# A change to a kernel

A Trainium2 kernel in raw Bass. Each change is traced through the code before it is run; then its result is given, and at the end why.

## The inputs

From the reference program:

~~~python
D_MODEL = 1024
BATCH = 1
SEQ = 512
DEPTH = 1
DEC_BATCH = 8
DEC_SEQ = 1
PAST_LEN = 2048
PAGE_SIZE = 128
HEAD_DIM = D_MODEL // 16
NSA_HEADS = 8
NSA_KV_HEADS = 2
NSA_GROUP = NSA_HEADS // NSA_KV_HEADS
MLSTM_HEADS = 4
POOL_GROUPS = 4
NSA_W = NSA_HEADS * HEAD_DIM
KV_W = NSA_KV_HEADS * HEAD_DIM
MLSTM_W = MLSTM_HEADS * HEAD_DIM
POOL_W = POOL_GROUPS * HEAD_DIM
MIX_W = NSA_W + MLSTM_W + POOL_W
IN_SPLITS = (NSA_W, 6 * KV_W, 3 * NSA_HEADS, 3 * MLSTM_W, 2 * MLSTM_HEADS, MLSTM_W, POOL_W)
IN_W = NSA_W + 6 * KV_W + 3 * NSA_HEADS + 3 * MLSTM_W + 2 * MLSTM_HEADS + MLSTM_W + POOL_W
CMP_STRIDE = 16
CMP_LEN = 2 * CMP_STRIDE
SLC_BLOCK = 64
SLC_RATIO = SLC_BLOCK // CMP_STRIDE
N_SEL = 16
WINDOW = 512
Q_BLOCK = 128
MLSTM_CHUNK = 64
POOL_WINDOWS = (2, 4, 8, 16)
POOL_STATE = 15
D_FF = 2816
FFN_CONV = 3
RMS_EPS = 1e-6
NEG = -1e30
FORCE = 1e6
kernel_name = 'hybrid_nsa_mlstm_pool_decoder_step'
~~~

The reference program's inputs, by name, type and shape:

~~~text
x_prompt: float32 [1, 512, 1024]
x_sample: float32 [8, 1, 1024]
cache_k: float32 [1, 160, 128, 2, 2, 64]
cache_v: float32 [1, 160, 128, 2, 2, 64]
cache_win_k: float32 [1, 8, 512, 2, 64]
cache_win_v: float32 [1, 8, 512, 2, 64]
state_mlstm_C: float32 [1, 8, 4, 64, 64]
state_mlstm_n: float32 [1, 8, 4, 64]
state_mlstm_m: float32 [1, 8, 4]
state_pool: float32 [1, 8, 15, 256]
state_ffn_conv: float32 [1, 8, 2, 5632]
page_table: int32 [8, 16]
c_prompt: float32 [1, 1024]
c_sample: float32 [8, 1024]
norm1_g: float32 [1, 1024]
norm2_g: float32 [1, 1024]
ada_w: float32 [1, 1024, 6144]
ada_b: float32 [1, 6144]
w_in: float32 [1, 1024, 2592]
nsa_cmp_pos: float32 [1, 2, 32, 64]
nsa_cmp_w: float32 [1, 2, 64, 64]
nsa_cmp_b: float32 [1, 2, 64]
mlstm_gate_b: float32 [1, 8]
pool_w: float32 [1, 4, 64, 64]
pool_scale: float32 [1, 256]
w_out: float32 [1, 1024, 1024]
ffn_w_up: float32 [1, 1024, 5632]
ffn_conv_w: float32 [1, 3, 5632]
ffn_conv_b: float32 [1, 5632]
ffn_w_down: float32 [1, 2816, 1024]
final_g: float32 [1024]
~~~

## The kernel

This version passes the check below. Parts that the changes do not touch are left out, as marked.

~~~python
from contextlib import ExitStack
import numpy as np
import concourse.bass as bass
from concourse import mybir
F32 = mybir.dt.float32
F32R = mybir.dt.float32r
I32 = mybir.dt.int32
ALU = mybir.AluOpType
ACT = mybir.ActivationFunctionType
AX = mybir.AxisListType.X
P = 128
D = 1024
KD = D // P
S = 512
NB = 8
T = S + NB
ST = S // P
HD = 64
G = 4
NH = 8
PAGE = 128
NPG = 16
NPHYS = 160
HALF = NPG // 2
NCB = 127
NCP = S // 16 - 1
NSB = 33
# ... lines 28 to 30 left out
SCALE = HD ** -0.5
NEG = -1e30
# ... lines 33 to 50 left out
PAR, NPAR = _layout([("g1", 8), ("g2", 8), ("gf", 8), ("ada_b", 48), ("conv_w", 132), ("conv_b", 44), ("pool_s", 2),
                     ("wpos", 64), ("bk", 1), ("gate_b", 1), ("igb", 1), ("fgb", 1), ("c", 72),
                     ("cw", 256), ("bv", 128), ("pw", 256), ("mn", 64), ("mm", 1)])
CON, NCON = _layout([("ident", 128), ("ones", 128), ("mean", 128), ("cq", 128), ("ct", 128), ("cadd", 124), ("cmul", 124),
                     ("rw", 2), ("rcnt", 32), ("grp", 64), ("newm", 8)])
HOT = 4 * P
# ... lines 57 to 74 left out
def places():
    out = []
    for g in range(NSLOT):
# ... lines 78 to 80 left out
        elif g >= NMAIN:
            out.append(("early", g - NMAIN))
        elif N_A <= g < len(PART1) and turn >= RAW:
            out.append(("extra", turn - RAW))
        elif N_A <= g < len(PART1):
            out.append(("raw", (N_A + turn) % RAW))
        else:
            out.append(("raw", g % RAW))
    return out
TOKEN_ITEMS = [n for n, (kind, t, _) in enumerate(PART1) if kind == "in" and t >= N_FM]
# ... lines 91 to 97 stand in the diff
        out.append(("lin", n))
        out += pend
        pend = [("turn", n)] if kind == "ada" else []
        if n - N_A in soft:
            out.append(("soft", soft[n - N_A]))
# ... lines 103 to 115 left out
def trunk_kernel(nc, xT, wst, par_d, con_d, hot_d, ltri_d, pt_d, cacheA, cacheV, winK, winV, mC, mst, plst, ffst,
                 o_y, o_fm, o_vn, o_st, o_snv, o_wk, o_wv, o_C, o_m, o_pool, o_sC, o_sn, o_sm, o_spool, o_ffp, o_ffs):
    with ExitStack() as ctx:
# ... lines 119 to 123 left out
        arena = sb("arena", [P, 30210])
        def at(name, col, shape, dt=F32):
            return nc.alloc_sbuf_tensor_at(name, shape, dt, offset=base + 4 * col)
        mix = arena[:, 0:4160].rearrange("p (k n) -> p k n", k=KD)
# ... lines 128 to 135 left out
        vpages = big[:, 17 * T:17 * T + 2 * NPG * P].rearrange("p (s j n) -> p s j n", s=2, j=NPG)
# ... lines 137 to 152 left out
        sall = sb("sall", [64, NPG * P + NB])
        scm = sb("scm", [64, P])
# ... lines 155 to 166 left out
        sn, gN, cout, smr, cst = lay(27464, [1152, 96, 260, 214, 1024])
# ... lines 168 to 170 left out
        KEEP = 4160
        ctmp, kN, wj, dt_, wk, hN, r36, mro, hot = lay(KEEP, [1024, 1024, 1280, 1024, 256, 1024, 512, 512, HOT])
        mrow = arena[:, KEEP + 7168:KEEP + 8192].rearrange("p (a n) -> p a n", a=2)
        kN = kN.rearrange("p (t i n) -> p t i n", t=2, i=ST)
        dt_ = dt_.rearrange("p (a n) -> p a n", a=2)
# ... lines 176 to 188 left out
        swin, ptS = lay(12480 + 17 * T + NB * S, [520, (NPG + ST + 3) * 64])
        rank, simp, sel = lay(0, [NSB * NSB, 136, 4 * 34])
# ... lines 191 to 216 left out
        mv = sb("mv", [P, 32])
        qc = sb("qc", [P, 16])
# ... lines 219 to 221 left out
        sg = sb("sg", [64, 4])
        ssx = sb("ssx", [64, 16])
        ps = ctx.enter_context(nc.psum_tensor("ps", [P, 8, 512], F32))
        def con_(name, a=0, b=None, rows=P):
            at, n = CON[name]
            return con[0:rows, at + a:at + (n if b is None else b)]
        def par_(name, a=0, b=None, lo=0, hi=P):
            at, n = PAR[name]
            return par[lo:hi, at + a:at + (n if b is None else b)]
# ... lines 231 to 250 left out
        rec_landed = sem("rec_landed")
# ... lines 252 to 264 left out
        cmp_scored, cmp_evac, sst_moved = sem("cmp_scored"), sem("cmp_evac"), sem("sst_moved")
# ... lines 266 to 270 left out
        bc_evac = sem("bc_evac")
        bc_done, mscore_done, dmask_done, dt_done, w_done = (sem("bc_done"), sem("mscore_done"), sem("dmask_done"),
                                                             sem("dt_done"), sem("w_done"))
        num_done, num_evac, hT_done, emo_ready, mmix_ready = (sem("num_done"), sem("num_evac"), sem("hT_done"),
                                                              sem("emo_ready"), sem("mmix_ready"))
        rows_moved, saz_ready, sln_ready, sexp_in, sexp_ready, srec_ready = (
            sem("rows_moved"), sem("saz_ready"), sem("sln_ready"), sem("sexp_in"), sem("sexp_ready"), sem("srec_ready"))
# ... lines 278 to 284 left out
        snew_done, wsc_done, wsc_evac, sgate_moved, sg_exp = (sem("snew_done"), sem("wsc_done"), sem("wsc_evac"),
                                                                       sem("sgate_moved"), sem("sg_exp"))
        w_moved = [sem(f"w_moved{i}") for i in range(4)]
        sx_in, sx_out, imp_in, imp_done, sp_ready, spT_done, spT_evac = (
            sem("sx_in"), sem("sx_out"), sem("imp_in"), sem("imp_done"), sem("sp_ready"), sem("spT_done"), sem("spT_evac"))
# ... lines 290 to 292 left out
        dve_step, pool_step = sem("dve_step"), sem("pool_step")
# ... lines 294 to 311 left out
        def windows_moved(eng):
            for done in w_moved:
                eng.wait_ge(done, 16 * NB // 4)
# ... lines 315 to 321 left out
        def _(sp):
# ... lines 323 to 360 left out
            sp.dma_start(cst[:, :], mC).then_inc(rec_landed, 16)
            sp.dma_start(zs[:, :, :, 0:15], plst).then_inc(rec_landed, 16)
            for b in range(NB):
                sp.dma_start(sg[b * 8:b * 8 + 8, 0:3], sn[b:b + 1, 768 + 64:768 + 88].rearrange("p (h r) -> p h r", h=8))\
                  .then_inc(sgate_moved, 16)
            for e in range(4):
                for hh in range(4):
                    r = slice(e * 32 + hh * 8, e * 32 + hh * 8 + 8)
                    sp.dma_start(smr[r, 0:128].rearrange("p (t d) -> p t d", t=2),
                                 sn[0:8, 0:512].rearrange("p (t h d) -> p t h d", t=2, h=4)[:, :, hh, :]).then_inc(rows_moved, 16)
                    sp.dma_start(smr[r, 128:144], sn[0:8, 512 + hh * 64 + e * 16:512 + hh * 64 + e * 16 + 16])\
                      .then_inc(rows_moved, 16)
                    sp.dma_start(smr[r, 144:146], sn[0:8, 768 + hh:768 + hh + 33:32], allow_slow_non_contiguous=True)\
                      .then_inc(rows_moved, 16)
# ... lines 375 to 391 left out
            sp.wait_ge(mmix_ready, 1)
            sp.dma_start(o_C, cout[0:HD, :, :]).then_inc(state_out, 16)
            sp.dma_start(o_m, mout[0:4, 0:1]).then_inc(state_out, 16)
            sp.wait_ge(sx_in, 3)
# ... lines 396 to 402 left out
            sp.dma_start(o_sC, cst[:, :]).then_inc(state_out, 16)
            sp.dma_start(o_sn, smr[0:32, 146:210]).then_inc(state_out, 16)
            sp.dma_start(o_sm, mv[0:32, 3:4]).then_inc(state_out, 16)
# ... lines 406 to 445 left out
        def _(pool):
            G = nc.gpsimd
# ... lines 448 to 461 left out
            def link(ins):
                chain[0] += 1
                ins.then_inc(pool_step, 1)
                pool.wait_ge(pool_step, chain[0])
# ... lines 466 to 496 left out
            for i, g in enumerate(SPLIT):
                if i == N_IN:
                    pool.wait_ge(con_landed, 16)
                    pool.wait_ge(rec_landed, 32)
                    pool.wait_ge(mmix_ready, 1)
# ... lines 502 to 506 left out
                nc.gpsimd.tensor_tensor(wR[:, i % 2, 1, :, :], raw[:, g % RAW, :, :], wR[:, i % 2, 0, :, :].bitcast(F32),
                                        ALU.subtract).then_inc(lo_ready, 1)
        @block.tensor
        def _(pe):
            mm = nc.tensor.matmul
            def norm_sum(k):
                pe.wait_ge(sq_ready, k + 1)
                mm(ps[:, 4, 0:TH], con_("mean"), sq[:, k % 2, 0:TH], start=(k == 0), stop=(k == KD - 1))
                mm(ps[:, 5, 0:TH], con_("mean"), sq[:, k % 2, TH:T], start=(k == 0), stop=(k == KD - 1)).then_inc(sq_used, 1)
            def norm_total(n):
                pe.wait_ge(sum_ready, n * (KD - 1))
                mm(ps[:, 4, 0:TH], con_("mean"), rstd[:, 0:TH], start=True, stop=True)
                mm(ps[:, 5, 0:TH], con_("mean"), rstd[:, TH:T], start=True, stop=True).then_inc(total_done, 1)
            PASSES = [(0, 0), (0, 1), (1, 0)]
            def product(n):
# ... lines 522 to 529 left out
                for j in range(chunks):
# ... lines 531 to 541 left out
                    for q, (wp, hp) in enumerate(PASSES):
                        for half in range(2):
                            last = mm(ps[:, a + half, 0:TH], wR[:, i % 2, wp, k, :], src[:, hp, j, half * TH:(half + 1) * TH],
# ... lines 545 to 547 left out
                    elif j == chunks - 1:
# ... lines 549 to 555 left out
            def step(ev):
# ... lines 557 to 568 left out
                elif ev[0] == "turn":
# ... lines 570 to 575 left out
                elif ev[0] == "tokens":
# ... lines 577 to 582 left out
                elif ev[0] == "slc":
                    _, b, s = ev
                    pe.wait_ge(cache_landed[s], 16 * HALF * (b + 1))
                    pe.wait_ge(qs_ready, 1)
                    if count["slc"]:
                        pe.wait_ge(slc_evac, count["slc"])
                    count["slc"] += 1
                    for j in range(2):
# ... lines 591 to 599 stand in the diff
                    for c in range(NPG):
                        nc.tensor.transpose(ps[:, 4 + c // 8, (c % 8) * 64:(c % 8 + 1) * 64], sall[:, c * P:(c + 1) * P],
                                            ident[0:64, 0:64])
                    for c in range(ST):
                        nc.tensor.transpose(ps[:, 6, c * 64:(c + 1) * 64], swin[0:64, c * P:(c + 1) * P], ident[0:64, 0:64])
                    nc.tensor.transpose(ps[0:NCB, 7, 0:64], scm[:, 0:NCB], ident[0:64, 0:64])
                    nc.tensor.transpose(ps[0:NB, 7, 64:128], sall[:, NPG * P:NPG * P + NB], ident[0:64, 0:64])
                    nc.tensor.transpose(ps[0:NB, 7, 128:192], swin[0:64, S:S + NB], ident[0:64, 0:64]).then_inc(spT_done, 1)
                elif ev[0] == "blocks":
# ... lines 609 to 613 left out
                    mm(ps[:, 4, 0:NCB], par_("cw", 0, P), pooled[:, 0, 0:NCB], start=True, stop=True)
                    mm(ps[0:NCB, 5, 0:P], pooled[:, 1, 0:NCB], par_("cw", P, 2 * P), start=True, stop=False)
                    mm(ps[0:NCB, 5, 0:P], con_("ones", 0, NCB, 1), par_("bv", hi=1), start=False, stop=True)\
                        .then_inc(blocks_done, 1)
                elif ev[0] == "cmp":
                    b = ev[1]
                    pe.wait_ge(blocks_evac, b + 1)
                    mm(ps[0:NH, 4, 0:NCB], qs[:, b, :], kct[:, 0:NCB], start=True, stop=True).then_inc(cmp_scored, 1)
# ... lines 622 to 640 left out
            mm(ps[:, 6, 0:NCP], par_("cw", 0, P), pooled[:, 0, 0:NCP], start=True, stop=True)
            mm(ps[0:NCP, 6, P:2 * P], pooled[:, 1, 0:NCP], par_("cw", P, 2 * P), start=True, stop=False)
            mm(ps[0:NCP, 6, P:2 * P], con_("ones", 0, NCP, 1), par_("bv", hi=1), start=False, stop=True).then_inc(blocks_done, 1)
            def window_scores(b):
# ... lines 645 to 648 left out
                mm(ps[0:NH, 2, :], qs[:, b, :], kwin[:, b, :], start=True, stop=True).then_inc(wsc_done, 1)
            pe.wait_ge(sn_evac, 1)
            pe.wait_ge(blocks_evac, NB + 1)
            for c in range(4 * ST):
# ... lines 653 to 656 left out
                last = mm(ps[:, r // 2, at:at + 2 * NCP], pT[:, r, i * P:(i + 1) * P], kct[:, 64:64 + 2 * NCP],
# ... lines 658 to 668 left out
            mm(ps[0:64, 6, 384:384 + NB], qs[:, :, :], sT[:, T_KS, :], start=True, stop=True)
            mm(ps[0:64, 6, 384 + NB:384 + 2 * NB], qs[:, :, :], sT[:, T_KW, :], start=True, stop=True).then_inc(snew_done, 1)
            def row_broadcast(hh):
                if hh:
                    pe.wait_ge(bc_evac, hh)
                mm(ps[:, 7, :], hot[0:4, hh * P:(hh + 1) * P], mro[0:4, :], start=True, stop=True).then_inc(bc_done, 1)
            def head_sums(hh, part):
# ... lines 676 to 679 left out
                for i in ((0, 1), (2,), (3,), ())[part]:
                    for j in range(i + 1):
                        at = OFF[j] + (i - j) * P
                        mm(ps[:, 6, i * 65:i * 65 + 65], wj[hh % 2][:, at:at + P], vm[:, j, hh, :], start=(j == 0), stop=(j == i))
                if part == 3:
                    for j in range(ST):
                        last = mm(ps[0:HD, 3, hh * 65:hh * 65 + 65], wk[hh % 2][:, j, :], vm[:, j, hh, :], start=(j == 0),
# ... lines 687 to 690 left out
            for q in range(21):
                if q < 16:
                    hh, j = q // 4, q % 4
                    rows, t = hr[hh % 2], hh // 2
                    if q >= 2:
                        pe.wait_ge(w_done, q - 1)
                    mm(ps[:, 4 + q % 2, 0:S - j * P], pT[rows, T_MK + t, j * P:(j + 1) * P], pT[rows, T_MQ + t, j * P:S],
                       start=True, stop=True).then_inc(mscore_done, 1)
                    if j == 1 and hh < 3:
# ... lines 700 to 705 stand in the diff
            for t in range(2):
                for i in range(ST):
                    last = nc.tensor.transpose(ps[:, 4 + t, i * P:(i + 1) * P], hN[:, i, t * P:(t + 1) * P], ident)
            last.then_inc(hT_done, 1)
# ... lines 710 to 716 left out
            for t in range(2):
                mm(ps[:, 4 + t, :], par_("pw", t * P, (t + 1) * P), md[:, t, :], start=True, stop=True)
                last = mm(ps[:, 6, t * NB:(t + 1) * NB], par_("pw", t * P, (t + 1) * P), mds[:, t, :], start=True, stop=True)
            last.then_inc(pool_mm, 1)
            def scores(u):
                hh, i = UNITS[u]
                rows, n = hr[hh // G], (i + 1) * P
                if u >= 2:
                    pe.wait_ge(p_exp, u - 1)
                for r, t in enumerate((T_KS, T_KW)):
                    last = mm(ps[:, 2 * (u % 2) + r, 0:n], pT[rows, hh % G, i * P:(i + 1) * P], pT[rows, t, 0:n],
                              start=True, stop=True)
                last.then_inc(qk_done, 1)
            def flip(u):
# ... lines 731 to 742 left out
            def values(u):
                hh, i = UNITS[u]
                rows = hr[hh // G]
# ... lines 746 to 751 left out
                out = ps[rows, 7, 0:P]
# ... lines 753 to 756 left out
                mm(out, vcp[0:NCP, rows], pcT[0:NCP, u % 2, :], start=False, stop=True).then_inc(pv_done, 1)
            def sample_values(b):
                pe.wait_ge(vcache_landed[b % 2], 16 * NPG * (b // 2 + 1))
# ... lines 760 to 804 left out
        def _(act):
            A = nc.scalar.activation
            chain = [0]
            def link(ins):
                chain[0] += 1
                ins.then_inc(act_step, 1)
                act.wait_ge(act_step, chain[0])
# ... lines 812 to 825 left out
            def normed(n, shift):
                act.wait_ge(h_sample, n + 1)
                A(hR[:, 0, :, S:T], sc2[:, :, 0:NB], ACT.Identity).then_inc(hs_hi, 1)
                for k in range(KD):
                    act.wait_ge(xn_ready, n * KD + k + 1)
                    A(hR[:, 0, k, 0:S], sq[:, k % 2, 0:S], ACT.Identity, bias=mod[:, shift + k, 0:1]).then_inc(h_hi, 1)
            act.wait_ge(par_landed, 16)
            A(sc2[:, :, :], par_("c").rearrange("p (k n) -> p k n", k=KD), ACT.Exp, scale=-1.0).then_inc(silu_exp, 1)
# ... lines 834 to 839 left out
            def step(ev):
                if ev[0] == "turn":
                    act.wait_ge(turn_done, count["turn"] + 1)
                    t = PART1[ev[1]][1]
                    A(mod[:, t, :], ps[:, 2 * (ev[1] % 2) + 1, 0:9], ACT.Identity, bias=par_("ada_b", t, t + 1)).then_inc(turn_evac, 1)
# ... lines 845 to 850 left out
                if ev[0] == "lin":
# ... lines 852 to 864 left out
                    scale = SCALE if T_MK <= t < T_MK + 2 else 1.0
                    two = ps[:, 2 * (n % 2):2 * (n % 2) + 2, 0:TH]
                    if t < N_FM:
                        A(sT[:, t, :], two[:, 1, TH - NB:TH], ACT.Identity, scale=scale)
                        A(pT[:, t, :].rearrange("p (a n) -> p a n", a=2), two, ACT.Identity, scale=scale).then_inc(evac_act, 1)
# ... lines 870 to 873 left out
                    if t == 3:
                        act.wait_ge(evac_act, n + 1)
                        act.wait_ge(memset_done, 2)
                        for hh in range(NH):
                            rows = hr[hh // G]
                            last = A(qs[rows, :, hh], sT[rows, hh % G, :], ACT.Identity)
                        last.then_inc(qs_ready, 1)
                elif ev[0] == "tokens":
# ... lines 882 to 895 left out
                elif ev[0] == "slc":
# ... lines 897 to 899 left out
                    if b and s == 0:
                        act.wait_ge(sst_moved, 32 * b)
# ... lines 902 to 905 left out
                elif ev[0] == "blocks":
                    act.wait_ge(blocks_done, ev[1] + 1)
                    A(kct[:, 0:NCB], ps[:, 4, 0:NCB], ACT.Identity, bias=par_("bk"))
                    A(vc[0:NCB, ev[1], :], ps[0:NCB, 5, 0:P], ACT.Identity).then_inc(blocks_evac, 1)
                elif ev[0] == "cmp":
                    b = ev[1]
                    act.wait_ge(cmp_scored, b + 1)
                    A(sst[0:NH, 2048:2048 + NCB], ps[0:NH, 4, 0:NCB], ACT.Identity).then_inc(cmp_evac, 1)
                    act.wait_ge(cmp_evac, b + 1)
# ... lines 915 to 938 stand in the diff
            act.wait_ge(sst_moved, 32 * NB)
            act.wait_ge(pooled_ready, NB + 1)
            for t in range(2):
                last = A(kN[:, t, :, :], ps[:, 4 + t, :].rearrange("p (i n) -> p i n", i=ST), ACT.Identity)
# ... lines 943 to 948 left out
            A(gN[:, :, :], ps[:, 3, :].rearrange("p (i n) -> p i n", i=ST)[:, :, 64:88], ACT.Exp, scale=-1.0).then_inc(g_exp, 1)
            act.wait_ge(blocks_done, NB + 1)
            for g in range(2):
                A(kct[hr[g], 64 + g * NCP:64 + (g + 1) * NCP], ps[hr[g], 6, 0:NCP], ACT.Identity, bias=par_("bk", lo=hr[g].start, hi=hr[g].stop))
            A(vcp[0:NCP, :], ps[0:NCP, 6, P:2 * P], ACT.Identity).then_inc(blocks_evac, 1)
            act.wait_ge(az_ready, 1)
            link(A(lfo[0:4, :], lfo[0:4, :], ACT.Exp, scale=-1.0))
            A(lfo[0:4, :], lfo[0:4, :], ACT.Ln, bias=1.0).then_inc(ln_ready, 1)
            def window_row(b):
# ... lines 958 to 963 left out
                act.dma_start(swin[8 * b:8 * b + 8, 0:S], sst[0:NH, at:at + S]).then_inc(w_moved[b % 4], 16)
# ... lines 965 to 969 left out
            A(enm[:, :, :], r4[:, :, 32:36], ACT.Exp, scale=-1.0).then_inc(rt_evac, 1)
            act.wait_ge(rt_evac, 1)
            for q in range(16):
# ... lines 973 to 975 left out
                for head in ([0] if q == 0 else [hh + 1] if j == 2 and hh < 3 else []):
                    act.wait_ge(bc_done, head + 1)
                    A(mrow[:, head % 2, :], ps[:, 7, :], ACT.Identity).then_inc(bc_evac, 1)
                if q == 0:
                    act.wait_ge(dmask_done, 1)
                last = A(dt_[:, q % 2, 0:P], dt_[:, q % 2, 0:P], ACT.Exp, bias=rT[:, j, hh:hh + 1])
                if j < 3:
                    last = A(dt_[:, q % 2, P:S - j * P], mrow[:, hh % 2, (j + 1) * P:S], ACT.Exp, bias=rT[:, j, hh:hh + 1])
# ... lines 984 to 989 stand in the diff
                load_weights(g)
            A(emos[:, :, :], sT[:, T_MO:T_MO + 2, :], ACT.Exp, scale=-1.0)
            A(dt_[:, :, :], pT[:, T_MO:T_MO + 2, 0:S], ACT.Exp, scale=-1.0).then_inc(emo_ready, 1)
            act.wait_ge(pcx_ready, 1)
            A(pc[:, :, 0:NCP], pc[:, :, 0:NCP], ACT.Exp, scale=SCALE).then_inc(pcx_exp, 1)
# ... lines 995 to 999 left out
            for u in range(NU + 1):
                if u < NU:
# ... lines 1002 to 1005 left out
                    for r in range(2):
                        last = A(pr[:, u % 2, r, 0:(i + 1) * P], ps[:, 2 * (u % 2) + r, 0:(i + 1) * P], ACT.Exp,
                                 bias=nmx[:, u % 2, r:r + 1], scale=SCALE, accum_out=sm[:, u % 2, r:r + 1])
# ... lines 1009 to 1017 left out
            for k in range(KD):
                if k == 0:
                    act.wait_ge(mix_ready, 1)
                A(hR[:, 0, k, :], mix[:, k, :], ACT.Identity).then_inc(h_hi, 1)
            nhi = N_IN + 2
            for m, (kind, t, _) in enumerate(PART2):
# ... lines 1024 to 1032 left out
                if kind == "out":
                    act.wait_ge(x_ready, t + 1)
                    squares(1, t)
                    if t == KD - 1:
# ... lines 1037 to 1040 left out
                        A(sall[0:9, 0:D].rearrange("p (a n) -> p a n", a=2), ps[0:9, 6:8, :], ACT.Identity).then_inc(late_evac, 1)
                elif kind == "up":
# ... lines 1043 to 1050 left out
                    A(yab[:, b, :], zb[:, b, 2:T + 2], ACT.Identity, bias=par_("conv_b", t, t + 1),
                      scale=par_("conv_w", 3 * t + 2, 3 * t + 3)).then_inc(y_ready, 1)
# ... lines 1053 to 1068 left out
        def _(dve):
            V = nc.vector
            chain = [0]
            def link(ins):
                chain[0] += 1
                ins.then_inc(dve_step, 1)
                dve.wait_ge(dve_step, chain[0])
# ... lines 1076 to 1129 left out
            V.tensor_tensor(sc[:, :, :], sc2[:, :, :], par_("c").rearrange("p (k n) -> p k n", k=KD), ALU.mult).then_inc(silu_ready, 1)
# ... lines 1131 to 1135 left out
            for b in range(NB):
# ... lines 1137 to 1140 left out
                V.tensor_tensor(pooled[:, :, 0:NCB], poolA[:, :, 0:NCB], poolB[:, :, 1:NCB + 1], ALU.add).then_inc(pooled_ready, 1)
# ... lines 1142 to 1152 left out
            link(V.tensor_scalar(r36[0:4, :], pT[0:4, T_G, 0:S], par_("gate_b", hi=4), None, ALU.add))
            link(V.tensor_scalar(bro[0:4, :], pT[32:36, T_G, 0:S], par_("gate_b", lo=32, hi=36), None, ALU.add))
            V.scalar_tensor_tensor(lfo[0:4, :], bro[0:4, :], -1.0, bro[0:4, :], ALU.mult, ALU.max).then_inc(az_ready, 1)
            dve.wait_ge(ln_ready, 1)
            link(V.scalar_tensor_tensor(lfo[0:4, :], bro[0:4, :], 0.0, lfo[0:4, :], ALU.min, ALU.subtract))
            link(V.tensor_tensor_scan(bro[0:4, :], lfo[0:4, :], zro[0:4, :], 0.0, ALU.add, ALU.add))
            link(V.tensor_tensor(r36[0:4, :], r36[0:4, :], bro[0:4, :], ALU.subtract))
# ... lines 1160 to 1165 left out
            def masked_row(q):
                hh, j = q // 4, q % 4
                dve.wait_ge(bc_evac, hh + 1)
                V.tensor_tensor(dt_[:, q % 2, 0:P], mrow[:, hh % 2, j * P:(j + 1) * P], con_("ct"), ALU.add)\
                    .then_inc(dmask_done, 1)
            def head_result(hh):
                dve.wait_ge(num_done, hh + 1)
                num = ps[:, 6, 0:4 * 65].rearrange("p (i n) -> p i n", i=ST)
                link(V.tensor_copy(d4[:, 0:4], num[:, :, HD]))
                link(V.scalar_tensor_tensor(d4[:, 4:8], d4[:, 0:4], -1.0, d4[:, 0:4], ALU.mult, ALU.max))
                link(V.tensor_tensor(d4[:, 4:8], d4[:, 4:8], enm[:, :, hh], ALU.max))
                link(V.reciprocal(d4[:, 4:8], d4[:, 4:8]))
# ... lines 1178 to 1183 stand in the diff
                    hh, j = q // 4, q % 4
                    if q < 15:
                        masked_row(q + 1)
                    dve.wait_ge(dt_done, q + 1)
# ... lines 1188 to 1190 left out
                    n = S - j * P
                    V.tensor_tensor(wj[hh % 2][:, OFF[j]:OFF[j] + n], ps[:, 4 + q % 2, 0:n], dt_[:, q % 2, 0:n], ALU.mult)
                    V.tensor_scalar(wk[hh % 2][:, j, :], kN[:, hh // 2, j, (hh % 2) * HD:(hh % 2 + 1) * HD],
                                    dt_[:, q % 2, n - 1:n], None, ALU.mult).then_inc(w_done, 1)
# ... lines 1195 to 1200 stand in the diff
            dve.wait_ge(csc_done, 1)
            dve.wait_ge(dt_done, 16)
            madd = con_("cadd").rearrange("p (i n) -> p i n", i=ST).unsqueeze(1).broadcast_to([P, 2, ST, NCP])
            for g in range(2):
# ... lines 1205 to 1210 left out
            link(V.tensor_reduce(mx[:, 0, :], pc[:, :, 0:NCP], AX, ALU.max))
            V.tensor_tensor(pc[:, :, 0:NCP], pc[:, :, 0:NCP], mx[:, 0, :].unsqueeze(2).broadcast_to([P, 32, NCP]), ALU.subtract)\
                .then_inc(pcx_ready, 1)
            dve.wait_ge(pcx_ready, 1)
            head_result(3)
            V.tensor_copy(cout[0:HD, :, :], ps[0:HD, 3, 0:260].rearrange("p (h n) -> p h n", h=4)).then_inc(cout_ready, 1)
# ... lines 1217 to 1225 stand in the diff
                mmul = con_("cmul").rearrange("p (i n) -> p i n", i=ST).unsqueeze(1).broadcast_to([P, 4, ST, NCP])
                link(V.tensor_tensor(p4, p4, mmul, ALU.mult))
            link(V.tensor_reduce(mx[:, 1, :], pc[:, :, 0:NCP], AX, ALU.add))
            link(V.tensor_scalar(mx[:, 1, :], mx[:, 1, :], float(np.finfo(np.float32).tiny), None, ALU.max))
            link(V.reciprocal(mx[:, 2, :], mx[:, 1, :]))
            g0 = gN[:, :, 0:22:3].rearrange("p i h -> p h i")
            link(V.tensor_tensor(mx[:, 3, :].rearrange("p (h i) -> p h i", h=NH), mx[:, 2, :].rearrange("p (h i) -> p h i", h=NH),
# ... lines 1233 to 1256 stand in the diff
            link(V.memset(sel[:, 0, NSB - 2:NSB], 1e6))
            s_i = sel[:, 0, 0:NSB].unsqueeze(1).broadcast_to([64, NSB, NSB])
            s_j = sel[:, 0, 0:NSB].unsqueeze(2).broadcast_to([64, NSB, NSB])
            rk = rank[0:64, :].rearrange("p (j i) -> p j i", j=NSB)
# ... lines 1261 to 1266 left out
            link(V.tensor_reduce(sel[:, 1, 0:NSB], rk, AX, ALU.add))
            link(V.tensor_scalar(sel[:, 2, 0:NSB], sel[:, 1, 0:NSB], float(NSEL) - 0.5, NEG, ALU.is_gt, ALU.mult))
            s3 = sall[:, 0:NPG * P].rearrange("p (n k) -> p n k", k=64)
            link(V.tensor_tensor(s3, s3, sel[:, 2, 0:32].unsqueeze(2).broadcast_to([64, 32, 64]), ALU.add))
            link(V.tensor_reduce(ssx[:, 6:7], sall[:, :], AX, ALU.max))
            V.tensor_scalar(ssx[:, 7:8], ssx[:, 6:7], -SCALE, None, ALU.mult).then_inc(sx_in, 1)
            link(V.tensor_scalar(scm[:, 0:NCB], scm[:, 0:NCB], sg[:, 0:1], None, ALU.mult))
            dve.wait_ge(sx_out, 3)
            for r, (n, buf) in enumerate(((8, sall[:, :]), (5, swin[0:64, 0:T]))):
                link(V.reciprocal(ssx[:, 10 + r:11 + r], ssx[:, n:n + 1]))
                link(V.tensor_tensor(ssx[:, 12 + r:13 + r], ssx[:, 10 + r:11 + r], sg[:, 1 + r:2 + r], ALU.mult))
                last = V.tensor_scalar(buf, buf, ssx[:, 12 + r:13 + r], None, ALU.mult)
            last.then_inc(sp_ready, 1)
            dve.wait_ge(spT_done, 1)
            V.tensor_copy(ptS[:, 0:NPG, :].rearrange("p (a c) r -> p a (c r)", a=2), ps[:, 4:6, :])
            V.tensor_copy(ptS[:, NPG:NPG + ST, :].rearrange("p c r -> p (c r)"), ps[:, 6, 0:256])
# ... lines 1283 to 1310 stand in the diff
            link(V.scalar_tensor_tensor(mv[:, 14:15], mv[:, 13:14], -1.0, mv[:, 13:14], ALU.mult, ALU.max))
            link(V.tensor_tensor(mv[:, 14:15], mv[:, 14:15], mv[:, 10:11], ALU.max))
            link(V.reciprocal(mv[:, 14:15], mv[:, 14:15]))
            link(V.tensor_scalar(qc[:, :], qc[:, :], mv[:, 9:10], None, ALU.mult))
            link(V.scalar_tensor_tensor(shh[:, :], v_, mv[:, 11:12], qc[:, :], ALU.mult, ALU.add))
            link(V.tensor_scalar(shh[:, :], shh[:, :], mv[:, 14:15], None, ALU.mult))
            link(V.tensor_copy(t_de, k_.unsqueeze(2).broadcast_to([P, 64, 16])))
            link(V.scalar_tensor_tensor(t_de, t_de, mv[:, 8:9], v_.unsqueeze(1).broadcast_to([P, 64, 16]), ALU.mult, ALU.mult))
            link(V.scalar_tensor_tensor(cst[:, :], cst[:, :], mv[:, 9:10], ctmp[:, :], ALU.mult, ALU.add))
            link(V.tensor_scalar(smr[:, 146:210], k_, mv[:, 8:9], None, ALU.mult))
            V.scalar_tensor_tensor(smr[:, 146:210], par_("mn"), mv[:, 9:10], smr[:, 146:210], ALU.mult, ALU.add)\
# ... lines 1322 to 1324 left out
            for t in range(2):
                V.tensor_scalar(mix[:, 6 + t, 0:S], ps[:, 4 + t, :], par_("pool_s", t, t + 1), None, ALU.mult)
                last = V.tensor_scalar(mix[:, 6 + t, S:T], ps[:, 6, t * NB:(t + 1) * NB], par_("pool_s", t, t + 1), None, ALU.mult)
            last.then_inc(side_mix, 1)
            NU = len(UNITS)
            for u in range(NU + 2):
                if u < NU:
# ... lines 1332 to 1336 left out
                    link(V.tensor_tensor(d, d, con_("cq").unsqueeze(1).broadcast_to([P, 2, P]), ALU.add))
                    link(V.tensor_reduce(nmx[:, a, :], two[:, :, 0:(i + 1) * P], AX, ALU.max))
                    V.tensor_scalar(nmx[:, a, :], nmx[:, a, :], -SCALE, None, ALU.mult).then_inc(mx_ready, 1)
# ... lines 1340 to 1348 left out
                if u < NU:
                    dve.wait_ge(p_exp, u + 1)
                    link(V.reciprocal(fac[:, a, :], sm[:, a, :]))
# ... lines 1352 to 1356 left out
                if u >= 2:
                    hh, i = UNITS[u - 2]
                    rows = hr[hh // G]
# ... lines 1360 to 1364 left out
                    V.tensor_copy(mix[rows, hh % G, i * P:(i + 1) * P], ps[rows, 7, 0:P]).then_inc(o_evac, 1)
# ... lines 1366 to 1370 left out
            for hh in range(NH):
                rows = hr[hh // G]
                last = V.tensor_copy(mix[rows, hh % G, S:T], ps[rows, 6, 0:64].rearrange("p (b r) -> p b r", b=NB)[:, :, hh])
            last.then_inc(mix_ready, 1)
            for k in range(KD):
                dve.wait_ge(h_hi, KD + k + 1)
                V.tensor_tensor(hR[:, 1, k, :], mix[:, k, :], hR[:, 0, k, :].bitcast(F32), ALU.subtract).then_inc(h_lo, 1)
# ... lines 1378 to 1393 left out
            for m, (kind, t, _) in enumerate(PART2):
# ... lines 1395 to 1407 left out
                elif kind == "up":
# ... lines 1409 to 1423 left out
                    else:
# ... lines 1425 to 1427 left out
                        V.tensor_tensor(fR[:, 1, j % FH, :], y, fR[:, 0, j % FH, :].bitcast(F32), ALU.subtract).then_inc(f_lo, 1)
# ... lines 1429 to 1445 left out
    def put(name, a, rows=P):
# ... lines 1447 to 1467 left out
def _stream(w):
# ... lines 1469 to 1475 left out
    rows = np.concatenate([w_out[:512].reshape(2, G, HD, D).transpose(1, 0, 2, 3).reshape(512, D), w_out[512:]])
# ... lines 1477 to 1482 left out
    def put(name, a, rows=slice(0, P)):
# ... lines 1484 to 1501 left out
    put("igb", np.tile(np.repeat(gb[:4], NB), 4))
    put("fgb", np.tile(np.repeat(gb[4:], NB), 4))
# ... lines 1504 to 1514 left out
    put("mn", np.tile(np.asarray(w["state_mlstm_n"])[0].transpose(1, 0, 2).reshape(32, HD), (4, 1)))
    put("mm", np.tile(np.asarray(w["state_mlstm_m"])[0].T.reshape(32, 1), (4, 1)))
# ... lines 1517 to 1579 left out
~~~

## The check

Each version is built for the chip and then run in the instruction-level simulator with its race detector on. The run must end, and the outputs must be finite and agree with the reference within bounds. A version can fail by a data race, a semaphore race, a deadlock, NaN or inf, wrong values, a read of memory that it has not written, or a refusal by the build. The simulator fills memory that was never written with NaN and refuses most reads of bytes that still belong to an earlier tile.

## Change 1, to the kernel above

~~~diff
--- before.py
+++ after.py
@@ -91,7 +91,7 @@
 PLACE = places()
 BEFORE = [max((o for o in range(g) if PLACE[o] == PLACE[g]), default=None) for g in range(NSLOT)]
 def events(first, last):
-    soft = {4: "cmp_exp", 6: "imp", 7: "win_exp", 13: "slc_exp", 16: "flip", 19: "ln", 21: "gates_exp"}
+    soft = {9: "slc_exp", 12: "flip"}
     out, pend = [], []
     for n in range(first, last):
         kind, t, _ = PART1[n]
@@ -591,9 +591,6 @@
                         last = mm(ps[0:NH, 6 + j, :].rearrange("p (j n) -> p j n", j=4), qs[:, b, :],
                                   pages[:, s, 4 * j:4 * j + 4, P:2 * P], start=True, stop=True)
                     last.then_inc(slc_scored, 1)
-                elif ev == ("soft", "imp"):
-                    pe.wait_ge(imp_in, 1)
-                    mm(ps[0:64, 7, 0:NCB], con_("grp", rows=64), scm[:, 0:NCB], start=True, stop=True).then_inc(imp_done, 1)
                 elif ev == ("soft", "flip"):
                     pe.wait_ge(mmix_ready, 1)
                     pe.wait_ge(sp_ready, 1)
@@ -700,6 +697,9 @@
                         row_broadcast(hh + 1)
                     if WINDOWS_FIRST + q < NB:
                         window_scores(WINDOWS_FIRST + q)
+                if q == 14:
+                    pe.wait_ge(imp_in, 1)
+                    mm(ps[0:64, 2, 0:NCB], con_("grp", rows=64), scm[:, 0:NCB], start=True, stop=True).then_inc(imp_done, 1)
                 if q >= 5:
                     head_sums((q - 5) // 4, (q - 5) % 4)
             pe.wait_ge(num_evac, 4)
@@ -915,24 +915,9 @@
                     act.wait_ge(slc_evac, 2 * b + 2)
                     act.dma_start(sall[8 * b:8 * b + 8, 0:2048], sst[0:NH, 0:2048]).then_inc(sst_moved, 16)
                     act.dma_start(scm[8 * b:8 * b + 8, 0:NCB], sst[0:NH, 2048:2048 + NCB]).then_inc(sst_moved, 16)
-                elif ev == ("soft", "cmp_exp"):
-                    act.wait_ge(sgate_moved, 16 * NB)
-                    A(sg[:, 0:3], sg[:, 0:3], ACT.Exp, scale=-1.0).then_inc(sg_exp, 1)
-                    act.wait_ge(sx_in, 1)
-                    A(scm[:, 0:NCB], scm[:, 0:NCB], ACT.Exp, bias=ssx[:, 1:2], scale=SCALE, accum_out=ssx[:, 2:3]).then_inc(sx_out, 1)
-                elif ev == ("soft", "win_exp"):
-                    act.wait_ge(sx_in, 2)
-                    A(swin[0:64, 0:T], swin[0:64, 0:T], ACT.Exp, bias=ssx[:, 4:5], scale=SCALE, accum_out=ssx[:, 5:6]).then_inc(sx_out, 1)
                 elif ev == ("soft", "slc_exp"):
                     act.wait_ge(sx_in, 3)
                     A(sall[:, :], sall[:, :], ACT.Exp, bias=ssx[:, 7:8], scale=SCALE, accum_out=ssx[:, 8:9]).then_inc(sx_out, 1)
-                elif ev == ("soft", "ln"):
-                    act.wait_ge(saz_ready, 1)
-                    link(A(mv[:, 4:5], mv[:, 4:5], ACT.Exp, scale=-1.0))
-                    A(mv[:, 4:5], mv[:, 4:5], ACT.Ln, bias=1.0).then_inc(sln_ready, 1)
-                elif ev == ("soft", "gates_exp"):
-                    act.wait_ge(sexp_in, 1)
-                    A(mv[:, 8:11], mv[:, 8:11], ACT.Exp).then_inc(sexp_ready, 1)
             for ev in EVENTS_A:
                 step(ev)
             act.wait_ge(kn_T, 1)
@@ -984,6 +969,20 @@
                 last.then_inc(dt_done, 1)
                 if WINDOWS_FIRST + q < NB:
                     window_row(WINDOWS_FIRST + q)
+                if q == 11:
+                    act.wait_ge(sgate_moved, 16 * NB)
+                    A(sg[:, 0:3], sg[:, 0:3], ACT.Exp, scale=-1.0).then_inc(sg_exp, 1)
+                    act.wait_ge(sx_in, 1)
+                    A(scm[:, 0:NCB], scm[:, 0:NCB], ACT.Exp, bias=ssx[:, 1:2], scale=SCALE, accum_out=ssx[:, 2:3]).then_inc(sx_out, 1)
+                if q == 13:
+                    act.wait_ge(sx_in, 2)
+                    A(swin[0:64, 0:T], swin[0:64, 0:T], ACT.Exp, bias=ssx[:, 4:5], scale=SCALE, accum_out=ssx[:, 5:6]).then_inc(sx_out, 1)
+                if q == 14:
+                    act.wait_ge(saz_ready, 1)
+                    link(A(mv[:, 4:5], mv[:, 4:5], ACT.Exp, scale=-1.0))
+                    A(mv[:, 4:5], mv[:, 4:5], ACT.Ln, bias=1.0).then_inc(sln_ready, 1)
+            act.wait_ge(sexp_in, 1)
+            A(mv[:, 8:11], mv[:, 8:11], ACT.Exp).then_inc(sexp_ready, 1)
             act.wait_ge(w_done, 16)
             act.wait_ge(num_done, 3)
             for g in range(N_A + RAW, N_A + RAW + EXTRA):
@@ -1178,6 +1177,38 @@
                 V.tensor_tensor(hN[:, :, hh * HD:(hh + 1) * HD], num[:, :, 0:HD], d4[:, 4:8].unsqueeze(2).broadcast_to([P, ST, HD]),
                                 ALU.mult).then_inc(num_evac, 1)
                 dve.wait_ge(num_evac, hh + 1)
+            def samples_cmp_max():
+                link(V.tensor_reduce(ssx[:, 0:1], scm[:, 0:NCB], AX, ALU.max))
+                V.tensor_scalar(ssx[:, 1:2], ssx[:, 0:1], -SCALE, None, ALU.mult).then_inc(sx_in, 1)
+            def samples_cmp_weights():
+                dve.wait_ge(sg_exp, 1)
+                link(V.tensor_scalar(sg[:, 0:3], sg[:, 0:3], 1.0, None, ALU.add))
+                link(V.reciprocal(sg[:, 0:3], sg[:, 0:3]))
+                dve.wait_ge(sx_out, 1)
+                link(V.reciprocal(ssx[:, 9:10], ssx[:, 2:3]))
+                V.tensor_scalar(scm[:, 0:NCB], scm[:, 0:NCB], ssx[:, 9:10], None, ALU.mult).then_inc(imp_in, 1)
+                link(V.memset(swin[0:64, 0:1], NEG))
+                link(V.tensor_reduce(ssx[:, 3:4], swin[0:64, 0:T], AX, ALU.max))
+                V.tensor_scalar(ssx[:, 4:5], ssx[:, 3:4], -SCALE, None, ALU.mult).then_inc(sx_in, 1)
+            dve.wait_ge(snew_done, 1)
+            dve.wait_ge(sst_moved, 32 * NB)
+            link(V.tensor_tensor(sall[:, NPG * P:NPG * P + NB], ps[0:64, 6, 384:384 + NB], con_("newm", rows=64), ALU.add))
+            link(V.tensor_tensor(swin[0:64, S:T], ps[0:64, 6, 384 + NB:384 + 2 * NB], con_("newm", rows=64), ALU.add))
+            q_, k_, v_ = smr[:, 0:64], smr[:, 64:128], smr[:, 128:144]
+            def samples_gates():
+                dve.wait_ge(rows_moved, 16 * 48)
+                dve.wait_ge(rec_landed, 32)
+                link(V.tensor_tensor(mv[:, 0:1], smr[:, 144:145], par_("igb"), ALU.add))
+                link(V.tensor_tensor(mv[:, 1:2], smr[:, 145:146], par_("fgb"), ALU.add))
+                V.scalar_tensor_tensor(mv[:, 4:5], mv[:, 1:2], -1.0, mv[:, 1:2], ALU.mult, ALU.max).then_inc(saz_ready, 1)
+            def samples_decay():
+                dve.wait_ge(sln_ready, 1)
+                link(V.scalar_tensor_tensor(mv[:, 1:2], mv[:, 1:2], 0.0, mv[:, 4:5], ALU.min, ALU.subtract))
+                link(V.tensor_tensor(mv[:, 2:3], mv[:, 1:2], par_("mm"), ALU.add))
+                link(V.tensor_tensor(mv[:, 3:4], mv[:, 2:3], mv[:, 0:1], ALU.max))
+                V.tensor_tensor(mv[:, 8:9], mv[:, 0:1], mv[:, 3:4], ALU.subtract)
+                V.tensor_tensor(mv[:, 9:10], mv[:, 2:3], mv[:, 3:4], ALU.subtract)
+                V.tensor_scalar(mv[:, 10:11], mv[:, 3:4], -1.0, None, ALU.mult).then_inc(sexp_in, 1)
             masked_row(0)
             for q in range(17):
                 if q < 16:
@@ -1195,6 +1226,14 @@
                     dve.wait_ge(w_done, q + 1)
                 if q >= 8 and q % 4 == 0:
                     head_result(q // 4 - 2)
+                if q == 9:
+                    samples_cmp_max()
+                if q == 12:
+                    samples_cmp_weights()
+                if q == 13:
+                    samples_gates()
+                if q == 15:
+                    samples_decay()
             dve.wait_ge(g_exp, 1)
             link(V.tensor_scalar(gN[:, :, :], gN[:, :, :], 1.0, None, ALU.add))
             link(V.reciprocal(gN[:, :, :], gN[:, :, :]))
@@ -1217,9 +1256,6 @@
             dve.wait_ge(emo_ready, 1)
             link(V.tensor_scalar(dt_[:, :, :], dt_[:, :, :], 1.0, None, ALU.add))
             link(V.reciprocal(dt_[:, :, :], dt_[:, :, :]))
-            dve.wait_ge(hT_done, 1)
-            windows_moved(dve)
-            V.tensor_tensor(mix[:, 4:6, 0:S], ps[:, 4:6, :], dt_[:, :, :], ALU.mult).then_inc(mmix_ready, 1)
             dve.wait_ge(pcx_exp, 1)
             for half in range(2):
                 p4 = pc[:, 16 * half:16 * half + 16, :].rearrange("p (a i) n -> p a i n", a=4)[:, :, :, 0:NCP]
@@ -1233,24 +1269,21 @@
                                  g0, ALU.mult))
             V.tensor_tensor(pc[:, :, 0:NCP], pc[:, :, 0:NCP], mx[:, 3, :].unsqueeze(2).broadcast_to([P, 32, NCP]), ALU.mult)\
                 .then_inc(pc_ready, 1)
-            dve.wait_ge(snew_done, 1)
-            dve.wait_ge(sst_moved, 32 * NB)
-            link(V.tensor_tensor(sall[:, NPG * P:NPG * P + NB], ps[0:64, 6, 384:384 + NB], con_("newm", rows=64), ALU.add))
-            link(V.tensor_tensor(swin[0:64, S:T], ps[0:64, 6, 384 + NB:384 + 2 * NB], con_("newm", rows=64), ALU.add))
-            link(V.tensor_reduce(ssx[:, 0:1], scm[:, 0:NCB], AX, ALU.max))
-            V.tensor_scalar(ssx[:, 1:2], ssx[:, 0:1], -SCALE, None, ALU.mult).then_inc(sx_in, 1)
-            dve.wait_ge(sg_exp, 1)
-            link(V.tensor_scalar(sg[:, 0:3], sg[:, 0:3], 1.0, None, ALU.add))
-            link(V.reciprocal(sg[:, 0:3], sg[:, 0:3]))
-            dve.wait_ge(sx_out, 1)
-            link(V.reciprocal(ssx[:, 9:10], ssx[:, 2:3]))
-            V.tensor_scalar(scm[:, 0:NCB], scm[:, 0:NCB], ssx[:, 9:10], None, ALU.mult).then_inc(imp_in, 1)
-            link(V.memset(swin[0:64, 0:1], NEG))
-            link(V.tensor_reduce(ssx[:, 3:4], swin[0:64, 0:T], AX, ALU.max))
-            V.tensor_scalar(ssx[:, 4:5], ssx[:, 3:4], -SCALE, None, ALU.mult).then_inc(sx_in, 1)
+            c_de = cst[:, :].rearrange("p (d e) -> p d e", e=16)
+            t_ed = ctmp[:, :].rearrange("p (e d) -> p e d", d=64)
+            t_de = ctmp[:, :].rearrange("p (d e) -> p d e", e=16)
+            link(V.tensor_tensor(t_ed, c_de.rearrange("p d e -> p e d"), q_.unsqueeze(1).broadcast_to([P, 16, 64]), ALU.mult))
+            link(V.tensor_reduce(qc[:, :], t_ed, AX, ALU.add))
+            link(V.tensor_tensor(ctmp[:, 0:64], q_, k_, ALU.mult))
+            link(V.tensor_reduce(mv[:, 11:12], ctmp[:, 0:64], AX, ALU.add))
+            link(V.tensor_tensor(ctmp[:, 0:64], q_, par_("mn"), ALU.mult))
+            link(V.tensor_reduce(mv[:, 12:13], ctmp[:, 0:64], AX, ALU.add))
+            dve.wait_ge(hT_done, 1)
+            windows_moved(dve)
+            V.tensor_tensor(mix[:, 4:6, 0:S], ps[:, 4:6, :], dt_[:, :, :], ALU.mult).then_inc(mmix_ready, 1)
             link(V.memset(simp[0:64, :], 0.0))
             dve.wait_ge(imp_done, 1)
-            link(V.tensor_copy(simp[0:64, 1:1 + NCB], ps[0:64, 7, 0:NCB]))
+            link(V.tensor_copy(simp[0:64, 1:1 + NCB], ps[0:64, 2, 0:NCB]))
             link(V.tensor_reduce(sel[:, 0, 0:NSB], simp[0:64, 0:132].rearrange("p (n r) -> p n r", r=4), AX, ALU.add))
             link(V.tensor_tensor(sel[:, 0, 0:NSB], sel[:, 0, 0:NSB], simp[0:64, 4:133:4], ALU.add))
             link(V.memset(sel[:, 0, 0:1], 1e6))
@@ -1283,28 +1316,6 @@
             V.tensor_copy(ptS[0:NCB, 20, :], ps[0:NCB, 7, 0:64])
             V.tensor_copy(ptS[0:NB, 21, :], ps[0:NB, 7, 64:128])
             V.tensor_copy(ptS[0:NB, 22, :], ps[0:NB, 7, 128:192]).then_inc(spT_evac, 1)
-            dve.wait_ge(rows_moved, 16 * 48)
-            dve.wait_ge(rec_landed, 32)
-            q_, k_, v_ = smr[:, 0:64], smr[:, 64:128], smr[:, 128:144]
-            link(V.tensor_tensor(mv[:, 0:1], smr[:, 144:145], par_("igb"), ALU.add))
-            link(V.tensor_tensor(mv[:, 1:2], smr[:, 145:146], par_("fgb"), ALU.add))
-            V.scalar_tensor_tensor(mv[:, 4:5], mv[:, 1:2], -1.0, mv[:, 1:2], ALU.mult, ALU.max).then_inc(saz_ready, 1)
-            dve.wait_ge(sln_ready, 1)
-            link(V.scalar_tensor_tensor(mv[:, 1:2], mv[:, 1:2], 0.0, mv[:, 4:5], ALU.min, ALU.subtract))
-            link(V.tensor_tensor(mv[:, 2:3], mv[:, 1:2], par_("mm"), ALU.add))
-            link(V.tensor_tensor(mv[:, 3:4], mv[:, 2:3], mv[:, 0:1], ALU.max))
-            V.tensor_tensor(mv[:, 8:9], mv[:, 0:1], mv[:, 3:4], ALU.subtract)
-            V.tensor_tensor(mv[:, 9:10], mv[:, 2:3], mv[:, 3:4], ALU.subtract)
-            V.tensor_scalar(mv[:, 10:11], mv[:, 3:4], -1.0, None, ALU.mult).then_inc(sexp_in, 1)
-            c_de = cst[:, :].rearrange("p (d e) -> p d e", e=16)
-            t_ed = ctmp[:, :].rearrange("p (e d) -> p e d", d=64)
-            t_de = ctmp[:, :].rearrange("p (d e) -> p d e", e=16)
-            link(V.tensor_tensor(t_ed, c_de.rearrange("p d e -> p e d"), q_.unsqueeze(1).broadcast_to([P, 16, 64]), ALU.mult))
-            link(V.tensor_reduce(qc[:, :], t_ed, AX, ALU.add))
-            link(V.tensor_tensor(ctmp[:, 0:64], q_, k_, ALU.mult))
-            link(V.tensor_reduce(mv[:, 11:12], ctmp[:, 0:64], AX, ALU.add))
-            link(V.tensor_tensor(ctmp[:, 0:64], q_, par_("mn"), ALU.mult))
-            link(V.tensor_reduce(mv[:, 12:13], ctmp[:, 0:64], AX, ALU.add))
             dve.wait_ge(sexp_ready, 1)
             link(V.tensor_tensor(mv[:, 11:12], mv[:, 11:12], mv[:, 8:9], ALU.mult))
             link(V.scalar_tensor_tensor(mv[:, 13:14], mv[:, 12:13], mv[:, 9:10], mv[:, 11:12], ALU.mult, ALU.add))
~~~

### Trace

1. The diff, hunk by hunk.
   - `soft` shrinks to `{9: "slc_exp", 12: "flip"}`.
   - PE: the `imp` event, a matmul into bank 7, is removed.
   - PE: at `q == 14` it returns, writing `ps[0:64, 2, 0:NCB]`, with `imp_in` and `imp_done`.
   - ACT: the `cmp_exp`, `win_exp`, `ln` and `gates_exp` events are removed.
   - ACT: they return at q = 11, 13, 14 and after the loop, touching `sg`, `scm`, `swin`, `ssx`, `mv`.
   - DVE: new helpers, plus the additions to `sall[:, 2048:2056]` and `swin[:, 512:520]` placed before `masked_row(0)`.
   - DVE: helper calls at q = 9, 12, 13, 15.
   - DVE: the `mix` product with `hT_done`, `windows_moved` and `mmix_ready` moves later.
   - DVE: the `cst`/`ctmp` products move earlier, and `simp` is copied from bank 2.
   - DVE: the old gate, decay and product lines are removed.

2. Event dictionary. The four dropped names have no remaining event, and each block returns elsewhere. `slc_exp` waits for `sx_in` 3, which DVE raises after `sel` is added to `sall`. `flip` waits for `mmix_ready` 1 and `sp_ready` 1. Neither count changes.

3. Does the new interleaving form a cycle? At q = 9 DVE needs `dt_done` 10, then raises `sx_in` to 1. ACT at q = 11 has raised `dt_done` to 12 before it waits for `sx_in` 1. DVE at q = 12 needs `dt_done` 13; ACT raises that at its q = 12, after its q = 11 block raised `sg_exp` and `sx_out` to 1. DVE then raises `imp_in` to 1 and `sx_in` to 2. ACT at q = 13 raises `dt_done` to 14 and then waits for `sx_in` 2, which is met. DVE at q = 13 raises `saz_ready`, ACT at q = 14 answers with `sln_ready`, and DVE at q = 15 consumes it and raises `sexp_in`. PE at q = 14 waits for `imp_in` 1, raised at DVE's q = 12. No printed wait points backwards.

4. Head results in that interval. DVE at q = 12 calls `head_result(1)`, which waits for `num_done` 2. PE reaches `head_sums(1, 3)` at q = 12, ahead of its new wait at 14. That order holds.

5. Early additions. `snew_done` comes from PE matmuls into bank 6 at 384:400, issued before the PE head loop. Could `head_sums` write bank 6 while DVE reads those columns? The first call is at PE q = 5, after `pe.wait_ge(w_done, q - 1)` with value 4. DVE raises `w_done` only after its linked additions. The bank 6 read is ordered. `sst_moved` 32*8 = 256 covers the rows of `sall` and `scm`. The `swin` addition touches columns 512:520 only, while the window transfers write 0:512.

6. `samples_cmp_max` at q = 9 reads `scm[:, 0:NCB]`. All its DMAs count in `sst_moved`, waited to 256 before the loop. Closed by `dve.wait_ge(sst_moved, 32 * NB)`.

7. `samples_cmp_weights` at q = 12 also does `link(V.memset(swin[0:64, 0:1], NEG))` and a `tensor_reduce` over `swin[0:64, 0:T]`. Who writes `swin[:, 0:512]`? The line is `act.dma_start(swin[8 * b:8 * b + 8, 0:S], sst[0:NH, at:at + S]).then_inc(w_moved[b % 4], 16)`, for b = 0 to 7. Each of the four semaphores ends at 32. `windows_moved` waits for `16 * NB // 4` = 32 on every one.

8. Does a window wait precede the memset? In the old order DVE ran `windows_moved(dve)` before the `mix` product, and the `swin` memset followed it. The new order runs the memset inside the q loop at 12, while `windows_moved(dve)` is still in front of the `mix` product, after the loop. The first, middle and last loop trips (q = 0, 8, 16) print waits on `bc_evac`, `dt_done`, `w_done` and `num_done`, none on `w_moved`. Lines 1188 to 1190 are left out; nothing printed shows a window wait there.

9. Could another chain cover it? `sx_out` 1 comes from ACT, which issued the window DMAs earlier. Issuing is not landing: the Trainium skill's page "DMA: Bandwidth & Descriptors" says the ordering available to an author is the completion semaphore at its full increment. ACT's q = 11 block waits for `sgate_moved` and `sx_in` only. Taking b = 7: `window_row(7)` is issued at q = 7 - WINDOWS_FIRST, and its rows 56:64 land at a time that DVE's q = 12 never observes. A reuse wait in the unseen part of `window_row` could cover earlier rows of a staging slot, but the last transfer on each semaphore has no later `window_row` to wait for it. The memset of column 0 and the DMA of columns 0:512 are an unordered write pair; the reduce is an unordered read. If the DMA lands late, column 0 also loses its NEG.

10. ACT at q = 13 exponentiates `swin[0:64, 0:T]` after `sx_in` 2. That count inherits the same missing wait, so this access is unordered against the transfers too.

11. Bank 2 of PSUM at q = 14. The earlier user is `window_scores` into `ps[0:NH, 2, :]`, last issued no later than q = 7. ACT's evacuation precedes its q = 11 block, which feeds `sx_out`, then `imp_in`, then PE. The write is ordered after it. The read is `V.tensor_copy(simp[0:64, 1:1 + NCB], ps[0:64, 2, 0:NCB])`, now after `mmix_ready`. PE's following event work uses `2 * (n % 2)` bank pairs, and `flip` at 12 is its first printed wait on DVE progress beyond that copy. The ada product lines and lines 710 to 716 are left out, so a second overlap in bank 2 is possible but not settled here.

12. Remaining moves. `q_, k_, v_` are views, defined before use. The `smr` columns are first computed on at q = 13, after `rows_moved` 768. `cst` has `rec_landed` 32 by then. `ctmp` at 4160:5184 is separate from `kN` and `dt_`. `dt_` holds the gate values until the later `mix` product, and no printed line between overwrites it. ACT's exponential of `mv[:, 8:11]` is ordered by `sexp_in`, and DVE resumes after `sexp_ready`.

13. Weighing. The semaphore interleaving advances and the values are formed in the same order as before. The fault met first is `swin`: the memset and reduce moved ahead of the only printed window wait on DVE, against DMAs that ACT merely issued. It does not depend on the schedule, since the detector needs an order and none exists. The bank 2 reuse is a second, less certain exposure. The forecast is a data race.

Verdict before the run: it fails with a data race (chance of passing: 6 in 100).

### Result

The version failed with a data race.

~~~text
RaceCondition: Single-core race (core 0)
WRITE(arena) without proper synchronization with prior op WRITE(arena) that updates w_moved0 to 32, but this WRITE only waited on w_moved0 >= 16. The prior op is SDMA packets on HWDGE queue of Activation (qActDynamicHW) engines 0,1,2,3,4,5,6,7 (#20 on engine 0).
Prior Instruction I-9755 : ACT DMACopy wait:S[wsc_evac]>=5 out=[dt.float32@arena_set+992136:[[30210, 8], [1, 512]]] in=[dt.float32@arena_set+1536:[[30210, 8], [1, 512]]] queue=qActDynamicHW mode=Copy oob_is_err=True cce_op=AluOpType.bypass single_packet=False ant_dge_precooked=False  update:S[w_moved0]+=16
Current Instruction I-11340 : DVE Memset out=[dt.float32@arena_set+25416:[[30210, 64], [1, 1]]] mode=Const constant=4048155338  update:S[dve_step]++1
~~~

## Trying a fix

Steps 7 to 9 found it: DVE Memset I-11340 writes `swin` column 0 having waited only for w_moved0 >= 16, while ACT DMACopy I-9755 raises it to 32. `windows_moved(dve)` must precede that memset. Step 11's bank 2 exposure is mended too: bank 7 is rewritten only by `flip`, behind `sp_ready`.

~~~diff
--- before.py
+++ after.py
@@ -700,5 +700,5 @@
                 if q == 14:
                     pe.wait_ge(imp_in, 1)
-                    mm(ps[0:64, 2, 0:NCB], con_("grp", rows=64), scm[:, 0:NCB], start=True, stop=True).then_inc(imp_done, 1)
+                    mm(ps[0:64, 7, 0:NCB], con_("grp", rows=64), scm[:, 0:NCB], start=True, stop=True).then_inc(imp_done, 1)
                 if q >= 5:
                     head_sums((q - 5) // 4, (q - 5) % 4)
@@ -1188,4 +1188,5 @@
                 link(V.reciprocal(ssx[:, 9:10], ssx[:, 2:3]))
                 V.tensor_scalar(scm[:, 0:NCB], scm[:, 0:NCB], ssx[:, 9:10], None, ALU.mult).then_inc(imp_in, 1)
+                windows_moved(dve)
                 link(V.memset(swin[0:64, 0:1], NEG))
                 link(V.tensor_reduce(ssx[:, 3:4], swin[0:64, 0:T], AX, ALU.max))
@@ -1284,5 +1285,5 @@
             link(V.memset(simp[0:64, :], 0.0))
             dve.wait_ge(imp_done, 1)
-            link(V.tensor_copy(simp[0:64, 1:1 + NCB], ps[0:64, 2, 0:NCB]))
+            link(V.tensor_copy(simp[0:64, 1:1 + NCB], ps[0:64, 7, 0:NCB]))
             link(V.tensor_reduce(sel[:, 0, 0:NSB], simp[0:64, 0:132].rearrange("p (n r) -> p n r", r=4), AX, ALU.add))
             link(V.tensor_tensor(sel[:, 0, 0:NSB], sel[:, 0, 0:NSB], simp[0:64, 4:133:4], ALU.add))
~~~

All window rows are issued before ACT's block at q = 11, which DVE has already awaited through `sx_out`, so the wait for 32 on each semaphore can end; memset, reduce and, through `sx_in` 2, ACT's exponential follow the transfers. Bank 7's last broadcast is evacuated before `masked_row(12)`, hence before `imp_in`. The main remaining risk is the earlier use of `ctmp` against left-out tenants of the same arena columns. Chance of passing: 72 in 100.

The patched version passed the check.

The pass confirms that the window wait ends and puts the transfers before the memset (not run on a chip). It cures the fault. The bank 7 move was not tested alone. "rewritten only by `flip`" is false: `values` also writes there, `out = ps[rows, 7, 0:P]`; `flip` is the next printed writer. "All window rows are issued before" q = 11 rests on left-out lines: that `WINDOWS_FIRST` is not negative, and that the rows below it are issued ahead of the loop.

## Why change 1 failed

The deciding rule is on the Trainium skill's DMA page: only the full increment shows that the data has landed. Before the change, `windows_moved(dve)` stood in front of the `mix` product, and the `swin` memset came later in DVE's program, so that wait protected it too. A chip would be exposed: a late transfer could overwrite NEG, or the maximum could be taken over stale columns (not run).

The move of `imp` to bank 7 answers a different, possible exposure, which the message does not name.

The trace in hindsight. The trace's forecast was right; steps 7 to 9 decided it. Step 9 used b = 7 as its example, while the message's transfer is b = 4; the step's reasoning about "the last transfer on each semaphore" covers both.

Step 2's "four dropped names" is a miscount: `soft` loses five, `imp` among them. Step 13's "in the same order as before" holds only within each chain of values: the gate and decay work now comes before the block selection, where it used to follow it.

Step 8 notes lines 1188 to 1190 as left out, and the message settles that they give no full wait on `w_moved0`. Step 11 rested on left-out lines for bank 2, and no run tests that doubt. The patched version does not have this exposure, since it writes and reads bank 7, whose next printed writer, the `flip` transposes, waits for `sp_ready`.

To carry over. When work on a buffer filled by DMAs is moved earlier, check that what showed every DMA that writes the bytes it touches to have landed, here a wait for the full counts, still comes before its first access to those bytes, on its own engine or through an engine that it waits for, even if that wait stood beside unrelated work. Bytes that the window transfers do not write, like columns 512:520 of `swin`, need no wait for those transfers.
